# A change to a kernel

A Trainium2 kernel in Tile. Each change is traced through the code before it is run; then its result is given, and at the end why.

## The inputs

From the reference program:

~~~python
D_MODEL = 1024
BATCH = 1
SEQ = 512
DEPTH = 1
CHUNK = 64
Q_BLOCK = 128
HEAD_DIM = 64
N_HEADS_SB = 8
N_HEADS_FOX = 8
D_SB = N_HEADS_SB * HEAD_DIM
D_FOX = N_HEADS_FOX * HEAD_DIM
N_BRANCH = 2
IN_SIZES = (D_SB, D_SB, D_SB, D_SB,
            D_FOX, D_FOX, D_FOX, D_FOX,
            N_HEADS_FOX,
            N_BRANCH * D_MODEL)
D_IN = sum(IN_SIZES)
EPS = 1e-6
NEG_BIG = -1e30
N_MEM = 256
MIX_WIDTH = D_MODEL
DA_WIDTH = MIX_WIDTH // 2
CV_WIDTH = MIX_WIDTH - DA_WIDTH
DA_HEADS = 4
DA_VDIM = DA_WIDTH // DA_HEADS
DA_QKDIM = DA_VDIM // 2
ROT_DIM = DA_QKDIM // 4
ROPE_THETA = 500000.0
CV_KERNEL = 31
X_HEADS = 4
X_HEAD_DIM = D_MODEL // X_HEADS
D_FF = 2816
FFN_KERNEL = 3
Q_COLS = DA_HEADS * 2 * DA_QKDIM
K_COLS = DA_HEADS * 2 * DA_QKDIM
V_COLS = DA_HEADS * DA_VDIM
CV_COLS = 2 * CV_WIDTH
IN_COLS = Q_COLS + K_COLS + V_COLS + CV_COLS
_drawn_inputs = setup_inputs
def setup_inputs(seed=0):
    out = dict(first_inputs(seed))
    for name, value in second_inputs(seed + 1).items():
        if name != "x":
            out[name + "_2"] = value
    return out
def setup_inputs(seed=0):
    import zlib
    import numpy as np
    out = dict(_drawn_inputs(seed))
    spreads = {}
    factors = {'norm_g': 5.564,
     'b_gate': 8.0,
     'norm_mix_g_2': 3.1,
     'lam_q1_2': 8.0,
     'lam_k1_2': 2.839,
     'subln_g_2': 5.929,
     'cv_dw_b_2': 3.525,
     'cv_ln_g_2': 6.006,
     'cv_ln_b_2': 6.723,
     'norm_cross_g_2': 8.0,
     'norm_mem_g_2': 8.0,
     'norm_ffn_g_2': 3.988,
     'norm_final_g_2': 2.855}
    for name, (base, spread) in spreads.items():
        noise = np.random.default_rng([zlib.crc32(name.encode()), seed]).standard_normal(out[name].shape)
        drawn = base * np.exp(spread * noise) if base else spread * noise
        out[name] = __import__('jax').numpy.asarray(drawn.astype(out[name].dtype))
    for name, factor in factors.items():
        out[name] = (out[name] * factor).astype(out[name].dtype)
    return out
~~~

## The kernel

This version passes the check below. Parts that the changes do not touch are left out, as marked.

~~~python
from contextlib import ExitStack
import concourse.bass as bass
import concourse.tile as tile
from concourse import mybir
from concourse._compat import with_exitstack
F32 = mybir.dt.float32
F32R = mybir.dt.float32r
BF16 = mybir.dt.bfloat16
I32 = mybir.dt.int32
AF = mybir.ActivationFunctionType
ALU = mybir.AluOpType
AX = mybir.AxisListType
PSUM = bass.MemoryType.PSUM
DRAM = bass.MemoryType.DRAM
P = 128
T = 512
NT = 4
D = 1024
KD = 8
NM = 256
NF = 22
EPS = 1e-6
NEG = -1e30
LAM_INIT = 0.2
PI = 3.1415925
C2PI = (6.28125, 0.0019350051879882812, 3.019813448190689e-07)
CV_UNITS = 1
UNITS = {}
N_UNITS = 0
def _add(name, n):
    global N_UNITS
    UNITS[name] = N_UNITS
    N_UNITS += n
for _name, _n in (
    ("shift", 8), ("scale", 8), ("mgate", 8), ("va", 4), ("za", 4), ("zb", 4), ("qa", 4), ("ka", 4),
    ("wf", 1), ("vb", 4), ("qb", 4), ("kb", 4), ("g", 16), ("osb", 4), ("ofox", 4), ("wout", 8),
    ("u2", 8), ("cd", 4 * CV_UNITS), ("v2", 4), ("q2", 4), ("k2", 4), ("mk", 8), ("mv", 8), ("wo2c", 4), ("wo2a", 4), ("cq", 8), ("co", 8),
# ... lines 38 to 46 left out
for _name, _n in (
    ("c", 8), ("b_shift", 8), ("b_scale", 8), ("b_mgate", 8), ("norm_g", 8), ("b_gate", 16),
    ("final_g", 8), ("g_mix", 8), ("g_cross", 8), ("g_mem", 8), ("g_ffn", 8), ("g_final", 8),
    ("subln", 1), ("cv_b", 4), ("ln_g", 4), ("ln_b", 4), ("cv_w", 4 * 31), ("ffn_w", 44 * 3),
    ("b_forget", 1), ("m_hi", 1), ("m_lo", 1),
):
# ... lines 53 to 69 stand in the diff
HT_TAG = "z"
CP_BUFS = 6
# ... lines 72 to 79 stand in the diff
    pe, act, dve, pool = nc.tensor, nc.scalar, nc.vector, nc.gpsimd
    def f32(ap):
        return ap.bitcast(F32)
    const = ctx.enter_context(tc.tile_pool(name="const", bufs=1))
    wrp = ctx.enter_context(tc.tile_pool(name="wr", bufs=3))
    whp = ctx.enter_context(tc.tile_pool(name="wh", bufs=3))
    wlp = ctx.enter_context(tc.tile_pool(name="wl", bufs=3))
    hp = ctx.enter_context(tc.tile_pool(name="h", bufs=24))
    smp = ctx.enter_context(tc.tile_pool(name="small", bufs=2))
    dramp = ctx.enter_context(tc.tile_pool(name="dram", bufs=1, space=DRAM))
    ps = ctx.enter_context(tc.tile_pool(name="ps", bufs=1, space=PSUM))
    def ps_lin(n=T):
        return ps.tile([P, n], F32, tag="lin", bufs=3, name="lin")
    def ps_z():
        return psz.tile([P, T], F32, tag="z", bufs=3, name="z")
    def ps_pv():
        return psz.tile([P, T], F32, tag="pv", bufs=1, name="pv")
    def ps_sm():
        return ps.tile([P, T], F32, tag="sm", bufs=1, name="sm")
    def htile(dt=F32R):
        return hp.tile([P, T], dt, tag="h", name="h")
    def mm(o, lhsT, rhs, start, stop):
        pe.matmul(o, lhsT=lhsT, rhs=rhs, start=start, stop=stop, skip_group_check=True)
    def load(i, n=D):
        raw = wrp.tile([P, D], F32, tag="wr", name="wr")
        nc.sync.dma_start(out=raw[:, :n], in_=wts[i, :, :n])
        return raw
    lo_on = {"D": dve, "P": pool}
    lo_seq = ["D", 0]
# ... lines 109 to 111 left out
    def split(raw, n=D):
        hi = whp.tile([P, D], F32R, tag="wh", name="wh")
        lo = wlp.tile([P, D], F32R, tag="wl", name="wl")
        act.copy(out=hi[:, :n], in_=raw[:, :n])
        lo_engine().tensor_tensor(out=lo[:, :n], in0=raw[:, :n], in1=f32(hi[:, :n]), op=ALU.subtract)
        return hi, lo
    def unit(name, j, n=D):
        return split(load(UNITS[name] + j, n), n)
    def mm3(o, wh, wl, xh, xl, start, stop):
        mm(o, wh, xh, start, False)
        mm(o, wh, xl, False, False)
        mm(o, wl, xh, False, stop)
    def lin_k(o, w, off, xs, start=True, stop=True):
        wh, wl = w
        n = len(xs)
        for j, (xh, xl) in enumerate(xs):
            c = slice(off + j * P, off + (j + 1) * P)
            mm3(o, wh[:, c], wl[:, c], xh, xl, start and j == 0, stop and j == n - 1)
    def chunk(name, c, xs, ps_=None):
        o = (ps_ or ps_lin)()
        lin_k(o, unit(name, c), 0, xs)
        return o
    def tok(name, xs, parts=(0,), ps_=None):
        banks = {p: [o(), o()] for p, o in zip(parts, ps_ or [ps_lin] * len(parts))}
# ... lines 136 to 152 stand in the diff
        act.copy(out=hi, in_=src)
        dve.tensor_tensor(out=lo, in0=src, in1=f32(hi), op=ALU.subtract)
        return hi, lo
    def scaled_split(src, g):
        hi, lo = htile(), htile()
        act.activation(out=hi, in_=src, func=AF.Identity, scale=g)
        dve.scalar_tensor_tensor(out=lo, in0=src, scalar=g, in1=f32(hi), op0=ALU.mult, op1=ALU.subtract)
        return hi, lo
    vecs = const.tile([P, N_VEC], F32, name="vecs")
    idf = const.tile([P, P + 8], F32, name="idf")
    start = ExitStack()
    st = start.enter_context(tc.tile_pool(name="start", bufs=1))
    xt0 = st.tile([P, KD, T], F32, name="xt0")
    def V(name, j=0, n=1):
        o = VEC[name][0] + j
        return vecs[:, o:o + n]
# ... lines 169 to 171 left out
    ones = const.tile([P, P], F32, name="ones")
    warm = const.tile([P, 1], F32, name="warm")
    ident = idf[:, :P]
    freq = idf[:, P:]
# ... lines 176 to 178 left out
    mfox = const.tile([P, P], BF16, name="mfox")
    def col_sums(accs, ps_=None):
        o = (ps_ or ps_sm)()
        for a, acc in enumerate(accs):
            for i in range(NT):
                pe.matmul(o[:, a * NT + i:a * NT + i + 1], lhsT=acc[:, i * P:(i + 1) * P],
                          rhs=ones[:, 0:1], start=True, stop=True)
        return o[:, :len(accs) * NT]
# ... lines 187 to 190 left out
        dve.reciprocal(out=o, in_=t)
# ... lines 192 to 195 left out
    def rsq_bits(o, v, bank):
        w = o.shape[1]
        y = bank[:, 32:32 + w]
        t, g = (smp.tile([P, 16], F32, tag="rq" + n, name="rq")[:, :w] for n in "tg")
        dve.tensor_scalar(out=y.bitcast(I32), in0=v.bitcast(I32), scalar1=1, scalar2=None,
                          op0=ALU.arith_shift_right)
        dve.tensor_scalar(out=y.bitcast(I32), in0=y.bitcast(I32), scalar1=-1, scalar2=0x5F3759DF,
                          op0=ALU.mult, op1=ALU.add)
        dve.tensor_scalar(out=g, in0=v, scalar1=-0.5, scalar2=None, op0=ALU.mult)
        for n in range(3):
            dve.tensor_tensor(out=t, in0=y, in1=g, op=ALU.mult)
            dve.tensor_tensor(out=t, in0=t, in1=y, op=ALU.mult)
            dve.scalar_tensor_tensor(out=o if n == 2 else y, in0=t, scalar=1.5, in1=y, op0=ALU.add, op1=ALU.mult)
# ... lines 209 to 212 left out
    def bcast_mm(col, b, nt=NT, eng=dve):
        ch = smp.tile([P, NT], F32R, tag="bch", name="bch")
        cl = smp.tile([P, NT], F32R, tag="bcl", name="bcl")
        act.copy(out=ch[:, :nt], in_=col)
        eng.tensor_tensor(out=cl[:, :nt], in0=col, in1=f32(ch[:, :nt]), op=ALU.subtract)
        for i in range(nt):
            o = b[:, i * P:(i + 1) * P]
            mm(o, ch[:, i:i + 1].to_broadcast([P, P]), identr, i == 0, False)
            mm(o, cl[:, i:i + 1].to_broadcast([P, P]), identr, False, i == nt - 1)
    def bcast(col, o, nt=NT, eng=dve, ps_=None):
        b = (ps_ or ps_sm)()
        bcast_mm(col, b, nt, eng)
        act.copy(out=o, in_=b[:, :nt * P])
    def add_squares(acc, src, first, scale=1.0):
# ... lines 227 to 229 left out
            q = smp.tile([P, T], F32, tag="sq", name="sq")
# ... lines 231 to 234 left out
    mrc = const.tile([P, 2], F32, name="mrc")
    mrb = const.tile([P, NM], F32, name="mrb")
# ... lines 237 to 245 left out
        for _ in range(n):
# ... lines 247 to 249 left out
    def memory(j):
# ... lines 251 to 253 left out
        raws.append(raw)
        for a in range(2):
            hi, lo = htile(), htile()
            src = raw[:, a * T:(a + 1) * T]
            for e in range(2):
                k = 4 * j + 2 * a + e
                m = slice(e * NM, (e + 1) * NM)
                g = V("g_mem", k)
                act.activation(out=hi[:, m], in_=src[:, m], func=AF.Identity, scale=g)
                dve.scalar_tensor_tensor(out=lo[:, m], in0=src[:, m], scalar=g, in1=f32(hi[:, m]),
                                         op0=ALU.mult, op1=ALU.subtract)
                ms.append((hi[:, m], lo[:, m]))
    def memory_squares():
        for raw in raws:
            act.activation(out=raw, in_=raw, func=AF.Square)
        s = raws[0]
        pool.tensor_tensor(out=s, in0=s, in1=raws[1], op=ALU.add)
        pool.tensor_tensor(out=s[:, :T], in0=s[:, :T], in1=s[:, T:], op=ALU.add)
        pool.tensor_tensor(out=s[:, :NM], in0=s[:, :NM], in1=s[:, NM:T], op=ALU.add)
    def memory_norm():
        o = ps_sm()
# ... lines 275 to 281 stand in the diff
            raw_of[n] = load(UNITS["mk"] + n)
    def mem_split(n):
        if n < 16:
            lo_seq[:] = START_LO[n], -1
            split_of[n] = split(raw_of.pop(n))
            mem_load(n + 3)
    def mem_unit(n):
        wh, wl = split_of.pop(n)
        q = st.tile([P, T], F32, tag="kvo", bufs=3, name="kvo")
        if n < 8:
            o = ps_lin()[:, :NM]
            lin_k(o, (wh, wl), 0, ms)
            return lambda: (act.copy(out=q[:, :NM], in_=o),
                            nc.gpsimd.dma_start(out=kv_d[n // 4, :, (n % 4) * NM:(n % 4 + 1) * NM], in_=q[:, :NM]))
        h, kk = n // 2 - 4, n % 2
        if kk == 0:
            bank[0] = ps_lin()
        o = bank[0]
        for j in range(4):
            k = 4 * kk + j
            xh, xl = ms[k]
            c = slice(j * 256, (j + 1) * 256)
            for i in range(2):
                oo = o[:, i * 256:(i + 1) * 256]
# ... lines 306 to 326 left out
    def ada(i):
# ... lines 328 to 331 left out
        else:
            act.activation(out=gain[:, j:j + 1], in_=m, func=AF.Identity, scale=V("norm_g", j),
                           bias=gain0[:, j:j + 1])
# ... lines 335 to 351 left out
    E_ = mybir.EngineType
    with tc.manual_schedule(engines={E_.PE, E_.Activation, E_.DVE, E_.Pool, E_.SP}):
# ... lines 354 to 360 left out
        act.copy(out=identr, in_=ident)
# ... lines 362 to 377 left out
        for n in range(17):
            if n < 16:
                mem_split(n + 2)
            if n < len(ADA_LOADS):
                for _ in range(ADA_LOADS[n]):
                    ada_load()
            if n == 0:
                memory_squares()
            if 1 <= n <= 4:
                squares_x(2 * n - 2)
                squares_x(2 * n - 1)
# ... lines 389 to 401 stand in the diff
    csts = st.tile([P, D], F32, tag="ar", bufs=AR_BUFS, name="csts")
    nc.sync.dma_start(out=csts[:, :CST["sel"][0]], in_=cst[:, :CST["sel"][0]])
    dve.tensor_copy(out=identb, in_=ident)
    dve.tensor_copy(out=msb, in_=C("msb"))
    dve.tensor_copy(out=mfox, in_=C("mfox"))
    start.close()
    psz = ctx.enter_context(tc.tile_pool(name="psz", bufs=1, space=PSUM))
    ROWS = (((0, 0),), ((1, 0), (3, 384)), ((2, 0),))
    BW = (512, 512, 256)
    COLS = (((3, 0),), ((2, 0), (0, 384)), ((1, 0),))
    E, O = slice(0, 64), slice(64, 128)
    class Lows:
        def __init__(self, ap, n=2):
            self.t, self.n = [], 0
            for j in range(n):
                le, lo = (ap.tile([P, T], F32R, name=f"kl{j}{x}") for x in "eo")
                pool.memset(f32(le[O]), 0.0)
                pool.memset(f32(lo[E]), 0.0)
                self.t.append((le, lo))
        def next(self):
            self.n += 1
            return self.t[self.n % len(self.t)]
    def qk_tiles(ap, lows, n=8):
        return [ap.tile([P, T], F32R, tag="qk", bufs=n, name="qk") for _ in range(4)] + [lows.next()]
    def q_stack(o, scale, qe, qo):
        act.activation(out=qe[E], in_=o[E], func=AF.Copy, scale=scale)
        act.activation(out=qo[O], in_=o[O], func=AF.Copy, scale=scale)
        dve.scalar_tensor_tensor(out=qe[O], in0=o[E], scalar=scale, in1=f32(qe[E]), op0=ALU.mult, op1=ALU.subtract)
        dve.scalar_tensor_tensor(out=qo[E], in0=o[O], scalar=scale, in1=f32(qo[O]), op0=ALU.mult, op1=ALU.subtract)
    def k_stack(o, ke, ko, kl):
        act.copy(out=ke[E], in_=o[E])
        act.copy(out=ko[O], in_=o[O])
        nc.sync.dma_start(out=f32(ke[O]), in_=f32(ke[E]))
        nc.sync.dma_start(out=f32(ko[E]), in_=f32(ko[O]))
        dve.tensor_tensor(out=kl[0][E], in0=o[E], in1=f32(ke[E]), op=ALU.subtract)
        dve.tensor_tensor(out=kl[1][O], in0=o[O], in1=f32(ko[O]), op=ALU.subtract)
    def row_scores(zz, i, odd, qkt, mask, first, extra=None):
        qe, qo, ke, ko, kl = qkt
        q, k = (qo, ko) if odd else (qe, ke)
        t = slice(i * P, (i + 1) * P)
        mm(zz, q[:, t], k[:, i * P:], first, False)
        mm(zz, q[:, t], kl[odd][:, i * P:], False, False)
        if extra is not None:
            sel, f = extra
            mm(zz, sel, f[:, i * P:], False, False)
        mm(zz[:, :P], identb, mask, False, True)
    def transposed(pt, ap, ps_=ps_z):
        out_ = {}
        where = {i: (b, o) for b, parts in enumerate(ROWS) for i, o in parts}
        for b, parts in enumerate(COLS):
            z = ps_()
            for c, o in parts:
                for i in range(c + 1):
                    rb_, ro = where[i]
                    ro += (c - i) * P
                    pe.transpose(z[:, o + i * P:o + (i + 1) * P], pt[rb_][:, ro:ro + P], ident)
            hi = ap.tile([P, BW[b]], F32R, tag=f"th{b}", bufs=1, name="th")
            lo = ap.tile([P, BW[b]], F32R, tag=f"tl{b}", bufs=1, name="tl")
            split_sb(z[:, :BW[b]], hi, lo)
            for c, o in parts:
                w = (c + 1) * P
                out_[c] = (hi[:, o:o + w], lo[:, o:o + w])
        return out_
    def p_tiles(ap):
        return [ap.tile([P, BW[b]], F32, tag=f"p{b}", bufs=2, name="p") for b in range(3)]
    b1 = ExitStack()
    b1p = b1.enter_context(tc.tile_pool(name="b1", bufs=1))
    gp = b1.enter_context(tc.tile_pool(name="gp", bufs=1))
    selr = gp.tile([P, 8, P], F32R, name="selr")
    sels = wrp.tile([P, D], F32, tag="wr", name="wr")
# ... lines 472 to 479 left out
    def values(name, first=False):
        v = ap.tile([P, NT, 4, 4, 64], F32R, tag="v", name="v")
        if first:
            banks = tok(name, hs, (0, 1), (ps_z, ps_mixed))
        else:
            banks = tok(name, hs, (0,)) + tok(name, hs, (1,))
        for half in range(2):
# ... lines 487 to 496 left out
        t = ap.tile([P, T], F32, tag="zs", bufs=4, name="zs")
# ... lines 498 to 500 left out
    def qk(qn, kn, c):
        qe, qo, ke, ko, kl = qkt = qk_tiles(ap, lows)
# ... lines 503 to 505 left out
    def head_out(v, p, odd, tt, zs):
        pv = ps_pv()
# ... lines 508 to 514 left out
        act.copy(out=y[r], in_=pv[x])
        dve.tensor_tensor(out=y[r], in0=pv[r], in1=y[r], op=ALU.add)
        pool.tensor_tensor(out=zs[r], in0=zs[r], in1=y[r], op=ALU.mult)
    def stick_head(qkt, v, p, odd, zs):
        pt = p_tiles(ap)
        for b, parts in enumerate(ROWS):
# ... lines 521 to 533 left out
        head_out(v, p, odd, transposed(pt, ap), zs)
    ya = []
    nxt = qk("qa", "ka", 0)
    for p in range(4):
        cur = nxt
        if p == 0:
            va = values("va", True)
            lo_seq[:] = B1_LO, -1
        zs = silu("za", p)
        for odd in range(2):
            stick_head(cur, va, p, odd, zs)
        ya.append(split_sb(zs))
        if p < 3:
            nxt = qk("qa", "ka", p + 1)
    lamt = smp.tile([P, T], F32, tag="sq", name="lamt")
    nc.sync.dma_start(out=lamt[:, :256], in_=lam_v)
    lv = lamt[:, :256].rearrange("p (a b d) -> p a b d", a=2, b=2)
    lw = lamt[:, 256:384].rearrange("p (a d) -> p a d", a=2)
    dve.tensor_tensor(out=lw, in0=lv[:, :, 0], in1=lv[:, :, 1], op=ALU.mult)
    lams = smp.tile([P, 2], F32, tag="nm2", bufs=4, name="lams")
    dve.tensor_reduce(out=lams, in_=lw, axis=AX.X, op=ALU.add)
    act.activation(out=lams, in_=lams, func=AF.Exp)
# ... lines 556 to 561 stand in the diff
    ft = gp.tile([P, T], F32, tag="f", bufs=3, name="ft")
    fm = gp.tile([P, T], F32, tag="f", bufs=3, name="fm")
    nF = gp.tile([P, T], F32R, name="nF")
    dve.tensor_scalar(out=ft, in0=fp, scalar1=V("b_forget"), scalar2=None, op0=ALU.add)
    act.activation(out=fm, in_=ft, func=AF.Abs)
    act.activation(out=fm, in_=fm, func=AF.Exp, scale=-1.0)
    act.activation(out=fm, in_=fm, func=AF.Ln, bias=1.0)
    dve.scalar_tensor_tensor(out=ft, in0=ft, scalar=0.0, in1=fm, op0=ALU.min, op1=ALU.subtract)
# ... lines 570 to 573 left out
    act.copy(out=fh, in_=fm)
    dve.tensor_tensor(out=fm, in0=fm, in1=f32(fh), op=ALU.subtract)
    dve.tensor_scalar(out=fm, in0=fm, scalar1=V("m_lo"), scalar2=None, op0=ALU.mult)
    dve.scalar_tensor_tensor(out=nF, in0=f32(fh), scalar=V("m_hi"), in1=fm, op0=ALU.mult, op1=ALU.add)
    def gate_chunk(c):
        o = chunk("g", c, hs)
        t = gp.tile([P, T], F32, tag="gt", bufs=8, name="gt")
        act.activation(out=t, in_=o, func=AF.Sigmoid, bias=V("b_gate", c))
# ... lines 582 to 585 left out
        for kk in range(2):
# ... lines 587 to 606 left out
    def fox_head(qkt, v, p, odd, zs):
        pt = p_tiles(ap)
        for b, parts in enumerate(ROWS):
            z = ps_z()
            for i, o in parts:
                zz = z[:, o:o + T - i * P]
                row_scores(zz, i, odd, qkt, mfox, o == 0, (selr[:, 2 * p + odd], nF))
            for i, o in parts:
                zz = z[:, o:o + T - i * P]
                pp = pt[b][:, o:o + T - i * P]
                nm = smp.tile([P, 1], F32, tag="nm", bufs=4, name="nm")
                dve.reduce_max(out=nm, in_=zz, axis=AX.X, negate=True)
                sm = smp.tile([P, 1], F32, tag="smc", bufs=4, name="smc")
# ... lines 620 to 642 left out
    xr_st = ctx.enter_context(tc.tile_pool(name="xres", bufs=1, side="right"))
    xr = xr_st.tile([P, KD, T], F32, name="xr")
# ... lines 645 to 660 left out
    dve.tensor_tensor(out=gfm, in0=V("final_g", 0, KD), in1=V("g_mix", 0, KD), op=ALU.mult)
    nacc = xr_st.tile([P, 2, T], F32, name="nacc")
    us = []
    for c in range(KD):
        o = chunk("wout", c, merged)
        xc = xr[:, c]
        dve.scalar_tensor_tensor(out=xc, in0=o, scalar=mgate[:, c:c + 1], in1=xc, op0=ALU.mult, op1=ALU.add)
        us.append(scaled_split(xc, gfm[:, c:c + 1]))
        add_squares(nacc[:, 0], xc, c == 0)
        add_squares(nacc[:, 1], xc, c == 0, scale=V("final_g", c))
    b1.close()
    r1c = const.tile([P, NT], F32, name="r1c")
    r12c = const.tile([P, NT], F32, name="r12c")
    rb = xr_st.tile([P, 2, T], F32, name="rb")
    cs = col_sums([nacc[:, 0], nacc[:, 1]])
    t4 = const.tile([P, NT], F32, name="t4")
    t5 = const.tile([P, NT], F32, name="t5")
    dve.tensor_scalar(out=t4, in0=cs[:, 0:NT], scalar1=1.0 / D, scalar2=EPS, op0=ALU.mult, op1=ALU.add)
    dve.tensor_scalar(out=t5, in0=cs[:, NT:2 * NT], scalar1=1.0 / D, scalar2=None, op0=ALU.mult)
    dve.scalar_tensor_tensor(out=t5, in0=t4, scalar=EPS, in1=t5, op0=ALU.mult, op1=ALU.add)
    rsq_v(r12c, t5)
    bcast(r12c, rb[:, 0])
# ... lines 683 to 743 stand in the diff
            for a in range(2):
                act.activation(out=g[:, a, :, 16:], in_=og[:, a, :, 16:], func=AF.Copy,
                               scale=r12c[:, 2 * tp + a:2 * tp + a + 1])
            cb, sb_ = (t[:, 2 * tp:2 * tp + 2].unsqueeze(2).to_broadcast([P, 2, 4, 8]) for t in (cosb, sinb))
            ta, tb = (smp.tile([P, 2, 4, 8], F32, tag="ro" + x, bufs=1, name="ro") for x in "ab")
            t1, t2 = og[:, :, :, 0:8], og[:, :, :, 8:16]
            dve.tensor_tensor(out=ta, in0=t2, in1=sb_, op=ALU.mult)
            dve.tensor_tensor(out=tb, in0=t1, in1=sb_, op=ALU.mult)
            dve.tensor_tensor(out=t1, in0=t1, in1=cb, op=ALU.mult)
# ... lines 753 to 843 stand in the diff
            else:
# ... lines 845 to 869 stand in the diff
                qa = q
                continue
# ... lines 872 to 921 stand in the diff
            add_squares(nacc[:, 0], xc, c == 0)
    b2.close()
    rsq(r1c, col_sums([nacc[:, 0]]), D)
    bcast(r1c, rb[:, 0])
    b3 = ExitStack()
    b3p = b3.enter_context(tc.tile_pool(name="b3", bufs=1))
    kvs = []
    for i in range(4):
        raw = wrp.tile([P, D], F32, tag="wr", name="wr")
# ... lines 931 to 933 left out
        if i < 2:
            raw4 = raw.rearrange("p (k m) -> p k m", k=4)
            pool.tensor_tensor(out=raw4, in0=raw4, in1=mrb.unsqueeze(1).to_broadcast([P, 4, NM]), op=ALU.mult)
            act.copy(out=hi, in_=raw)
            pool.tensor_tensor(out=lo, in0=raw, in1=f32(hi), op=ALU.subtract)
        else:
            act.activation(out=hi, in_=raw, func=AF.Copy, scale=mrc[:, i - 2:i - 1])
            dve.scalar_tensor_tensor(out=lo, in0=raw, scalar=mrc[:, i - 2:i - 1], in1=f32(hi),
                                     op0=ALU.mult, op1=ALU.subtract)
        kvs.append((hi, lo))
# ... lines 944 to 953 left out
    def cross_head(h, qh):
        pt = b3p.tile([P, NT, NM], F32, tag="pt", bufs=2, name="pt")
        for tp in range(2):
            z = ps_z()
            for b in range(2):
                i = 2 * tp + b
                t = slice(i * P, (i + 1) * P)
                for a in range(2):
                    c = 2 * h + a
                    kh, kl = kvs[c // 4]
# ... lines 964 to 966 left out
            nm = smp.tile([P, 2], F32, tag="nm2", bufs=4, name="nm2")
# ... lines 968 to 970 left out
            for b in range(2):
                act.activation(out=pt[:, 2 * tp + b], in_=z3[:, b], func=AF.Exp, bias=nm[:, b:b + 1],
                               accum_out=sm[:, b:b + 1])
# ... lines 974 to 985 left out
        for a in range(2):
            pv = ps_pv()
            cc = slice(h * NM + a * P, h * NM + (a + 1) * P)
# ... lines 989 to 998 left out
    us = []
# ... lines 1000 to 1010 left out
    zs = []
# ... lines 1012 to 1015 left out
        return b4p.tile([P, T], F32R, tag="zz", bufs=2 * (NF - 4), name="zz")
# ... lines 1017 to 1033 left out
        zs.append(split_sb(a, hi=hi, lo=lo))
# ... lines 1035 to 1045 left out
    last = [unit("down", 3 * (KD - 1) + g, n * P) for g, n in enumerate(G3)]
    H = T // 2
    for half in range(2):
# ... lines 1049 to 1054 left out
        q = smp.tile([P, T], F32, tag="sq", name="sq")[:, :H]
        act.activation(out=q, in_=xc, func=AF.Square)
        cs = ps_sm()
# ... lines 1058 to 1065 left out
        act.copy(out=rbt, in_=b[:, :H])
# ... lines 1067 to 1078 left out
def _layout(i):
# ... lines 1080 to 1104 left out
    cd = np.zeros((4, CV_UNITS, P, 8, P), np.float32)
# ... lines 1106 to 1165 left out
def _build(arrays):
# ... lines 1167 to 1169 left out
    for name, a in arrays.items():
        ins[f"in_{name}"] = a
        args.append(nc.dram_tensor(f"in_{name}", a.shape, mybir.dt.from_np(a.dtype), kind="ExternalInput").ap())
    args.append(nc.dram_tensor("out_0", (D, T), F32, kind="ExternalOutput").ap())
# ... lines 1174 to 1182 left out
~~~

## The check

Each version is built for the chip and then run in the instruction-level simulator with its race detector on. The run must end, and the outputs must be finite and agree with the reference within bounds. A version can fail by a data race, a semaphore race, a deadlock, NaN or inf, wrong values, a read of memory that it has not written, or a refusal by the build. The simulator fills memory that was never written with NaN and refuses most reads of bytes that still belong to an earlier tile. Tile gives a tile its slot at its first write; tiles of one tag take their slots in the order in which the code first writes them, while other ready work may be reordered; a deadlock over slots is found when the kernel is built. The race detector takes semaphore waits and drains, with what follows from them, as order. Queue order serves between TensorE's matmuls and transposes, except in the row-tile case below; on another engine it does not order a compute instruction's write after an earlier compute instruction's read, whatever the distance. It also counts as data races, when nothing orders them, two engines on one PSUM bank and 32-partition quadrant, reads included; two matmuls from different row tiles of one tiling mode into one bank and quadrant; and two Pool instructions in which different Q7 cores both read or both write the same 16 partitions, the cores being counted from each operand's start partition. A wait on an engine's compute instruction covers its earlier compute instructions. Most reads of SBUF or PSUM bytes last written under another tensor's name are refused, padding included.

## Change 1, to the kernel above

~~~diff
--- before.py
+++ after.py
@@ -53,17 +53,17 @@
     _vadd(_name, _n)
 CST = {"ident": (0, 128), "freq": (128, 8), "msb": (136, 128), "mfox": (264, 128), "sel": (392, 1024)}
 N_CST = 1416
-START_LO = "DDPPDPPDPPDPPDPP"
+START_LO = "DDDDDDDDPDPDPPDP"
 AR_BUFS = 8
 ADA_LOADS = (2, 1, 1, 2, 1, 1, 2, 1, 1, 2, 1, 1)
 ADA_AT = (5, 5, 6, 7, 8, 8, 9, 10, 12, 12, 13, 14, 15, 15, 16, 16)
-NORM_AT = (8, 10)
+NORM_AT = (8, 11)
 B1_LO = "DP"
 B2_LO = "P"
 SPIN = (6, 8)
 DENSE_LO = "DP"
 FFN_LO = "DP"
-CONV_POOL = 9
+CONV_POOL = 8
 QK_BUFS = 6
 N_ZB = 3
 TR_TAG = "pv"
@@ -72,8 +72,12 @@
 END_POOL = ((1, 2, 3, 4, 5, 6), (2, 5))
 END_PAIRS = (0, 2, 4, 6)
 CQ_PS = "zlzlllll"
-GLU_LO = "PPD"
-MIX = "q0 u0 f0 u1 f1 v0 c0 c1 b0 u2 b1 q1 u3 c2 f2 c3 v1 l f3 b2 b3"
+BLOCKS = ("q2:0 q2:1 k2:0 k2:1 u2:0 u2:4 v2:0 v2:1 q2:2 q2:3 k2:2 k2:3 cd:0 u2:1 u2:5 v2:2 v2:3 cd:1 u2:2 u2:6 u2:3 "
+          "cd:2 u2:7 wo2a:0 wo2a:1 cd:3 wo2a:2 wo2a:3")
+AFTER = {4: "q0", 5: "k0", 6: "s0", 7: "t0 q1", 8: "x0 k1", 9: "v0 s1", 10: "n0 t1", 11: "o0 x1", 12: "v1 q2",
+         13: "n1 k2", 14: "o1 s2", 15: "t2 q3", 16: "x2 k3", 17: "v2 s3", 18: "n2 t3", 19: "o2 x3", 20: "v3",
+         21: "n3", 22: "o3", 26: "l0", 27: "l1"}
+FILL_V, FILL_P = 4, 3
 @with_exitstack
 def block_kernel(ctx, tc, wts, vec, c_row, lam_v, cst, x_t, mem_t, pos, out):
     nc = tc.nc
@@ -136,17 +140,21 @@
         for kk in range(2):
             for p in parts:
                 wh, wl = unit(name, 2 * p + kk)
-                for j in range(4):
-                    k = 4 * kk + j
-                    xh, xl = xs[k]
-                    c = slice(j * 256, (j + 1) * 256)
-                    for i in range(NT):
-                        o = banks[p][i // 2][:, (i % 2) * 256:(i % 2) * 256 + 256]
-                        t = slice(i * P, (i + 1) * P)
-                        mm(o, xh[:, t], wh[:, c], k == 0 and i % 2 == 0, False)
-                        mm(o, xh[:, t], wl[:, c], False, False)
-                        mm(o, xl[:, t], wh[:, c], False, k == 7)
+                tok_unit(banks[p], wh, wl, kk, xs)
         return [banks[p] for p in parts]
+    def tok_unit(banks, wh, wl, kk, xs):
+        for tp in range(2):
+            for j in range(4):
+                k = 4 * kk + j
+                xh, xl = xs[k]
+                c = slice(j * 256, (j + 1) * 256)
+                for a in range(2):
+                    i = 2 * tp + a
+                    o = banks[tp][:, a * 256:(a + 1) * 256]
+                    t = slice(i * P, (i + 1) * P)
+                    mm(o, xh[:, t], wh[:, c], k == 0 and a == 0, False)
+                    mm(o, xh[:, t], wl[:, c], False, False)
+                    mm(o, xl[:, t], wh[:, c], False, k == 7)
     def split_sb(src, hi=None, lo=None):
         hi = htile() if hi is None else hi
         lo = htile() if lo is None else lo
@@ -275,7 +283,6 @@
         for i in range(2):
             mm(o[:, i:i + 1], raws[0][:, i * P:(i + 1) * P], ones[:, 0:1], True, True)
         rsq(mrc, o[:, :2], D)
-        bcast(mrc, mrb, 2)
     raw_of, split_of, bank = {}, {}, [None]
     def mem_load(n):
         if n < 16:
@@ -389,13 +396,16 @@
             out_ = mem_unit(n) if n < 16 else lambda: None
             if n == NORM_AT[0]:
                 rsq(xrc, col_sums([xacc]), D)
+            if n == NORM_AT[0] + 1:
                 bcast_mm(xrc, xrb)
             if n == NORM_AT[1]:
                 memory_norm()
+            if n == NORM_AT[1] + 1:
+                bcast(mrc, mrb, 2)
             for i in range(16):
                 if ADA_AT[i] == n:
                     ada(i)
-                    if i % 2 and n > NORM_AT[0]:
+                    if i % 2 and n > NORM_AT[0] + 1:
                         while 2 * len(hs) < i:
                             token_h(len(hs))
             out_()
@@ -556,6 +566,34 @@
     nlam = const.tile([P, 1], F32, name="nlam")
     dve.tensor_tensor(out=nlam, in0=lams[:, 1:2], in1=lams[:, 0:1], op=ALU.subtract)
     dve.tensor_scalar(out=nlam, in0=nlam, scalar1=-LAM_INIT, scalar2=None, op0=ALU.add)
+    posi = smp.tile([P, NT], I32, tag="posi", bufs=1, name="posi")
+    nc.sync.dma_start(out=posi, in_=pos)
+    posf = smp.tile([P, NT], F32, tag="posf", bufs=1, name="posf")
+    dve.tensor_copy(out=posf, in_=posi)
+    ang = smp.tile([P, NT, 8], F32, tag="ang", bufs=1, name="ang")
+    rk = smp.tile([P, NT, 8], F32, tag="rk", bufs=1, name="rk")
+    rkh = smp.tile([P, NT, 8], F32, tag="rkh", bufs=1, name="rkh")
+    cosb = const.tile([P, NT, 8], F32, name="cosb")
+    sinb = const.tile([P, NT, 8], F32, name="sinb")
+    for i in range(NT):
+        dve.tensor_scalar(out=ang[:, i], in0=freq, scalar1=posf[:, i:i + 1], scalar2=None, op0=ALU.mult)
+    MAGIC = 12582912.0
+    def ts(o, i, a, op):
+        dve.tensor_scalar(out=o, in0=i, scalar1=a, scalar2=None, op0=op)
+    ts(rk, ang, 0.15915494309189535, ALU.mult)
+    ts(rk, rk, MAGIC, ALU.add)
+    ts(rk, rk, -MAGIC, ALU.add)
+    ts(rkh, rk, MAGIC * 2048.0, ALU.add)
+    ts(rkh, rkh, -MAGIC * 2048.0, ALU.add)
+    dve.tensor_tensor(out=rk, in0=rk, in1=rkh, op=ALU.subtract)
+    for cc in C2PI:
+        for kk in (rkh, rk):
+            dve.scalar_tensor_tensor(out=ang, in0=kk, scalar=-cc, in1=ang, op0=ALU.mult, op1=ALU.add)
+    dve.tensor_scalar(out=ang, in0=ang, scalar1=-PI, scalar2=PI, op0=ALU.max, op1=ALU.min)
+    act.activation(out=sinb, in_=ang, func=AF.Sin)
+    act.activation(out=cosb, in_=ang, func=AF.Abs)
+    dve.tensor_scalar(out=cosb, in0=cosb, scalar1=-1.0, scalar2=1.5707963267948966, op0=ALU.mult, op1=ALU.add)
+    act.activation(out=cosb, in_=cosb, func=AF.Sin)
     wfh, wfl = unit("wf", 0)
     fp = ps_lin()
     lin_k(fp, (wfh, wfl), 0, hs)
@@ -683,61 +721,57 @@
     rsq_v(r1c, t4)
     r1b = ps_pv()
     bcast_mm(r1c, r1b)
-    for c in range(KD):
-        dve.scalar_tensor_tensor(out=xr[:, c], in0=xr[:, c], scalar=V("final_g", c), in1=r1b,
-                                 op0=ALU.mult, op1=ALU.mult)
     b2 = ExitStack()
     b2p = b2.enter_context(tc.tile_pool(name="b2", bufs=1))
     lo_seq[:] = B2_LO, -1
     PADW = T + 30
-    cps = {}
-    def glu(c):
-        cp = b2p.tile([P, PADW], F32, tag="cp", bufs=CP_BUFS, name="cp")
-        pool.memset(cp[:, T:], 0.0)
-        oa = chunk("u2", c, us)
-        ob = chunk("u2", 4 + c, us)
-        sg = b2p.tile([P, T], F32, tag="cpr", bufs=2, name="sg")
-        dve.tensor_tensor(out=cp[:, :T], in0=oa, in1=rb[:, 0], op=ALU.mult)
-        dve.tensor_tensor(out=sg, in0=ob, in1=rb[:, 0], op=ALU.mult)
-        act.activation(out=sg, in_=sg, func=AF.Sigmoid)
-        pool.tensor_tensor(out=cp[:, :T], in0=cp[:, :T], in1=sg, op=ALU.mult)
-        cps[c] = cp
-    posi = b2p.tile([P, NT], I32, name="posi")
-    nc.sync.dma_start(out=posi, in_=pos)
-    posf = b2p.tile([P, NT], F32, name="posf")
-    dve.tensor_copy(out=posf, in_=posi)
-    ang = b2p.tile([P, NT, 8], F32, name="ang")
-    rk = b2p.tile([P, NT, 8], F32, name="rk")
-    rkh = b2p.tile([P, NT, 8], F32, name="rkh")
-    cosb = b2p.tile([P, NT, 8], F32, name="cosb")
-    sinb = b2p.tile([P, NT, 8], F32, name="sinb")
-    for i in range(NT):
-        dve.tensor_scalar(out=ang[:, i], in0=freq, scalar1=posf[:, i:i + 1], scalar2=None, op0=ALU.mult)
-    MAGIC = 12582912.0
-    def ts(o, i, a, op):
-        dve.tensor_scalar(out=o, in0=i, scalar1=a, scalar2=None, op0=op)
-    ts(rk, ang, 0.15915494309189535, ALU.mult)
-    ts(rk, rk, MAGIC, ALU.add)
-    ts(rk, rk, -MAGIC, ALU.add)
-    ts(rkh, rk, MAGIC * 2048.0, ALU.add)
-    ts(rkh, rkh, -MAGIC * 2048.0, ALU.add)
-    dve.tensor_tensor(out=rk, in0=rk, in1=rkh, op=ALU.subtract)
-    for cc in C2PI:
-        for kk in (rkh, rk):
-            dve.scalar_tensor_tensor(out=ang, in0=kk, scalar=-cc, in1=ang, op0=ALU.mult, op1=ALU.add)
-    dve.tensor_scalar(out=ang, in0=ang, scalar1=-PI, scalar2=PI, op0=ALU.max, op1=ALU.min)
-    act.activation(out=sinb, in_=ang, func=AF.Sin)
-    act.activation(out=cosb, in_=ang, func=AF.Abs)
-    dve.tensor_scalar(out=cosb, in0=cosb, scalar1=-1.0, scalar2=1.5707963267948966, op0=ALU.mult, op1=ALU.add)
-    act.activation(out=cosb, in_=cosb, func=AF.Sin)
+    cps, gates = {}, {}
     for t in (cosb, sinb):
-        for i in range(NT):
-            dve.tensor_scalar(out=t[:, i], in0=t[:, i], scalar1=r12c[:, i:i + 1], scalar2=None, op0=ALU.mult)
+        dve.tensor_tensor(out=t, in0=t, in1=r12c.unsqueeze(2).to_broadcast([P, NT, 8]), op=ALU.mult)
     sg8 = b2p.tile([P, 1], F32, name="sg8")
     dve.tensor_scalar(out=sg8, in0=V("subln"), scalar1=1.0 - LAM_INIT, scalar2=None, op0=ALU.mult)
-    def rotated(name, half):
-        res = []
-        for tp, o in enumerate(tok(name, us, (half,))[0]):
+    v2h = b2p.tile([P, NT, T], F32R, name="v2h")
+    v2l = b2p.tile([P, NT, T], F32R, name="v2l")
+    lows2 = Lows(b2p, 1)
+    cacc, y2c, y2a = [], [], []
+    csum = nacc[:, 1]
+    lns = {}
+    fill_v, fill_p = [], []
+    def fill(n, q=fill_v):
+        for _ in range(min(n, len(q))):
+            q.pop(0)()
+    for c in range(KD):
+        fill_v.append(lambda c=c: dve.scalar_tensor_tensor(
+            out=xr[:, c], in0=xr[:, c], scalar=V("final_g", c), in1=r1b, op0=ALU.mult, op1=ALU.mult))
+    def names():
+        for b in BLOCKS.split():
+            n, j = b.split(":")
+            yield n, int(j)
+    blocks = list(names())
+    raw_of, split_of, banks = {}, {}, {}
+    def block_load(i):
+        if i < len(blocks):
+            raw_of[i] = load(UNITS[blocks[i][0]] + blocks[i][1])
+    def block_split(i):
+        if i < len(blocks):
+            split_of[i] = split(raw_of.pop(i))
+            block_load(i + 3)
+    def projected(name, half, kk, w):
+        if kk == 0:
+            banks[name] = ps_lin(), ps_lin()
+        tok_unit(banks[name], *w, kk, us)
+        if kk == 0:
+            return
+        for tp, o in enumerate(banks.pop(name)):
+            if name == "v2":
+                for a in range(2):
+                    i = 2 * tp + a
+                    oo = o[:, a * 256:(a + 1) * 256]
+                    s = (slice(None), i, slice(half * 256, half * 256 + 256))
+                    act.activation(out=v2h[s], in_=oo, func=AF.Copy, scale=r12c[:, i:i + 1])
+                    dve.scalar_tensor_tensor(out=v2l[s], in0=oo, scalar=r12c[:, i:i + 1], in1=f32(v2h[s]),
+                                             op0=ALU.mult, op1=ALU.subtract)
+                continue
             qs = htile(F32).rearrange("p (a b) -> p a b", a=2)
             og = o.rearrange("p (a g d) -> p a g d", a=2, d=64)
             g = qs.rearrange("p a (g d) -> p a g d", d=64)
@@ -753,91 +787,34 @@
             dve.tensor_tensor(out=t2, in0=t2, in1=cb, op=ALU.mult)
             dve.tensor_tensor(out=g[:, :, :, 0:8], in0=t1, in1=ta, op=ALU.subtract)
             dve.tensor_tensor(out=g[:, :, :, 8:16], in0=t2, in1=tb, op=ALU.add)
-            res.append(qs)
-        return res
-    def head_t(qs, a):
-        z = {"z": ps_z, "lin": ps_lin, "pv": ps_pv}[HT_TAG]()
-        for i in range(NT):
-            pe.transpose(z[:, i * P:(i + 1) * P], qs[i // 2][:, i % 2, a * P:(a + 1) * P], ident)
-        return z
-    v2h = b2p.tile([P, NT, T], F32R, name="v2h")
-    v2l = b2p.tile([P, NT, T], F32R, name="v2l")
-    def values2(half):
-        for tp, o in enumerate(tok("v2", us, (half,))[0]):
-            for a in range(2):
-                i = 2 * tp + a
-                oo = o[:, a * 256:(a + 1) * 256]
-                s = (slice(None), i, slice(half * 256, half * 256 + 256))
-                act.activation(out=v2h[s], in_=oo, func=AF.Copy, scale=r12c[:, i:i + 1])
-                dve.scalar_tensor_tensor(out=v2l[s], in0=oo, scalar=r12c[:, i:i + 1], in1=f32(v2h[s]),
-                                         op0=ALU.mult, op1=ALU.subtract)
-    lows2 = Lows(b2p, 1)
-    def diff_front(h, qs, ks):
-        qe, qo, ke, ko, kl = qkt = qk_tiles(b2p, lows2, QK_BUFS)
-        q_stack(head_t(qs, h % 2), 0.125, qe, qo)
-        k_stack(head_t(ks, h % 2), ke, ko, kl)
-        pt, pq = ([b2p.tile([P, BW[b]], F32, tag=f"p{b}", bufs=4, name="p") for b in range(3)] for _ in range(2))
-        s0 = smp.tile([P, NT], F32, tag="s0", name="s0")
-        for b, parts in enumerate(ROWS):
-            if BW[b] <= 256:
-                z = ps_z()
-                zs = [z[:, :256], z[:, 256:]]
-            else:
-                zs = [ps_z(), ps_z()]
-            for m in (1, 0):
-                for i, o in parts:
-                    row_scores(zs[m][:, o:o + T - i * P], i, m, qkt, mfox, o == 0 and (m == 1 or BW[b] > 256))
-            for i, o in parts:
-                n = slice(o, o + T - i * P)
-                nm = smp.tile([P, 2], F32, tag="nm2", bufs=4, name="nm2")
-                s_ = smp.tile([P, 1], F32, tag="smc", bufs=4, name="smc")
-                for m in (1, 0):
-                    dve.reduce_max(out=nm[:, m:m + 1], in_=zs[m][:, n], axis=AX.X, negate=True)
-                    if m:
-                        act.activation(out=pq[b][:, n], in_=zs[1][:, n], func=AF.Exp, bias=nm[:, 1:2], accum_out=s_)
-                    else:
-                        act.activation(out=zs[0][:, n], in_=zs[0][:, n], func=AF.Exp, bias=nm[:, 0:1],
-                                       accum_out=s0[:, i:i + 1])
-                dve.reciprocal(out=s_, in_=s_)
-                dve.tensor_scalar(out=s_, in0=s_, scalar1=s0[:, i:i + 1], scalar2=nlam, op0=ALU.mult, op1=ALU.mult)
-                dve.scalar_tensor_tensor(out=pt[b][:, n], in0=pq[b][:, n], scalar=s_, in1=zs[0][:, n],
-                                         op0=ALU.mult, op1=ALU.add)
-        return h, pt, s0
-    def diff_back(h, pt, s0):
-        tt = transposed(pt, b2p, {"z": ps_z, "lin": ps_lin, "pv": ps_pv}[TR_TAG])
-        pv = ps_pv()
-        for c in (3, 2, 1, 0):
-            hc = slice(h * P, (h + 1) * P)
-            mm3(pv[:, :(c + 1) * P], v2h[:, c, hc], v2l[:, c, hc], tt[c][0], tt[c][1], c == 3, c == 0)
-        ah = b2p.tile([P, T], F32, tag="at", bufs=2, name="ah")
-        aq = smp.tile([P, T], F32, tag="sq", name="aq")
-        act.activation(out=aq, in_=pv, func=AF.Square)
-        act.copy(out=ah, in_=pv)
-        act.activation(out=s0, in_=s0, func=AF.Square, scale=EPS ** 0.5)
+            rows_of.setdefault((name, half), []).append(qs)
+    rows_of = {}
+    def glu(j, w):
+        c = j % 4
         o = ps_lin()
-        cs = col_sums([aq], lambda: o)
-        v = o[:, 16:16 + NT]
-        dve.scalar_tensor_tensor(out=v, in0=cs, scalar=1.0 / P, in1=s0, op0=ALU.mult, op1=ALU.add)
-        rsq_bits(s0, v, o)
-        b = ps_lin()
-        bcast_mm(s0, b)
-        dve.tensor_tensor(out=b, in0=ah, in1=b, op=ALU.mult)
-        return scaled_split(b, sg8)
-    cacc, csum = [], []
-    NPE = 8 * CV_UNITS
-    def conv(c):
+        lin_k(o, w, 0, us)
+        if j < 4:
+            cp = cps[c] = b2p.tile([P, PADW], F32, tag="cp", bufs=CP_BUFS, name="cp")
+            pool.memset(cp[:, T:], 0.0)
+            dve.tensor_tensor(out=cp[:, :T], in0=o, in1=rb[:, 0], op=ALU.mult)
+            return
         cp = cps[c]
+        sg = b2p.tile([P, T], F32, tag="cpr", bufs=2, name="sg")
+        dve.tensor_tensor(out=sg, in0=o, in1=rb[:, 0], op=ALU.mult)
+        act.activation(out=sg, in_=sg, func=AF.Sigmoid)
+        pool.tensor_tensor(out=cp[:, :T], in0=cp[:, :T], in1=sg, op=ALU.mult)
+        xs = tuple(b2p.tile([P, PADW], F32R, tag=t, bufs=1, name=t) for t in ("cph", "cpl"))
+        gates[c] = split_sb(cp, *xs)
+    def conv(c, w):
+        cp = cps[c]
+        xh, xl = gates.pop(c)
         def tap(j):
             return cp[:, 30 - j:30 - j + T], V("cv_w", c * 31 + j)
-        xh, xl = (b2p.tile([P, PADW], F32R, tag=t, bufs=1, name=t) for t in ("cph", "cpl"))
-        split_sb(cp, xh, xl)
+        fill(99)
         cz = ps_sm()
-        for g in range(CV_UNITS):
-            lin_k(cz, unit("cd", CV_UNITS * c + g), 0,
-                  [(xh[:, 30 - j:30 - j + T], xl[:, 30 - j:30 - j + T]) for j in range(8 * g, 8 * g + 8)],
-                  start=g == 0, stop=g == CV_UNITS - 1)
+        lin_k(cz, w, 0, [(xh[:, 30 - j:30 - j + T], xl[:, 30 - j:30 - j + T]) for j in range(8)])
         cb_ = (rb[:, 1], nacc[:, 0])[c % 2]
-        for j in range(31 - CONV_POOL, 31):
+        def pool_tap(j):
             x_, w_ = tap(j)
             if j == 31 - CONV_POOL:
                 act.activation(out=cb_, in_=x_, func=AF.Identity, scale=w_, bias=V("cv_b", c))
@@ -845,25 +822,30 @@
                 pr = b2p.tile([P, T], F32, tag="cpr", bufs=2, name="cpr")
                 act.activation(out=pr, in_=x_, func=AF.Copy, scale=w_)
                 pool.tensor_tensor(out=cb_, in0=cb_, in1=pr, op=ALU.add)
-        for j in range(NPE, 31 - CONV_POOL):
+        def vector_tap(j):
             x_, w_ = tap(j)
             dve.scalar_tensor_tensor(out=cz, in0=x_, scalar=w_, in1=cz, op0=ALU.mult, op1=ALU.add)
-        ca = b2p.tile([P, PADW], F32, tag="cp", bufs=CP_BUFS, name="ca")[:, :T]
-        dve.tensor_tensor(out=ca, in0=cz, in1=cb_, op=ALU.add)
-        cacc.append(ca)
-        if c == 1:
-            csum.append(nacc[:, 1])
-            pool.tensor_tensor(out=csum[0], in0=cacc[0], in1=ca, op=ALU.add)
-        elif c == 2:
-            pool.tensor_tensor(out=csum[0], in0=csum[0], in1=ca, op=ALU.add)
-    y2c = []
-    def layer_norm():
-        lmean = ps_lin()
-        pe.matmul(lmean, lhsT=ones, rhs=csum[0], start=True, stop=False)
-        pe.matmul(lmean, lhsT=ones, rhs=cacc[3], start=False, stop=True)
-        lvar = ps_lin()
+        def last():
+            fill(99, fill_p)
+            ca = b2p.tile([P, PADW], F32, tag="cp", bufs=CP_BUFS, name="ca")[:, :T]
+            dve.tensor_tensor(out=ca, in0=cz, in1=cb_, op=ALU.add)
+            cacc.append(ca)
+            if c == 1:
+                pool.tensor_tensor(out=csum, in0=cacc[0], in1=ca, op=ALU.add)
+            elif c == 2:
+                pool.tensor_tensor(out=csum, in0=csum, in1=ca, op=ALU.add)
+        fill_p.extend(lambda j=j: pool_tap(j) for j in range(31 - CONV_POOL, 31))
+        fill_v.extend(lambda j=j: vector_tap(j) for j in range(8, 31 - CONV_POOL))
+        fill_v.append(last)
+    def norm_mean():
+        o = lns["mean"] = ps_lin()
+        pe.matmul(o, lhsT=ones, rhs=csum, start=True, stop=False)
+        pe.matmul(o, lhsT=ones, rhs=cacc[3], start=False, stop=True)
+    def norm_squares():
+        lvar = lns["var"] = ps_lin()
         for c in range(4):
-            dve.scalar_tensor_tensor(out=cacc[c], in0=lmean, scalar=-1.0 / T, in1=cacc[c], op0=ALU.mult, op1=ALU.add)
+            dve.scalar_tensor_tensor(out=cacc[c], in0=lns["mean"], scalar=-1.0 / T, in1=cacc[c],
+                                     op0=ALU.mult, op1=ALU.add)
             q = b2p.tile([P, T], F32, tag="cpr", bufs=2, name="cpr")
             act.activation(out=q, in_=cacc[c], func=AF.Square)
             if c % 2 == 0:
@@ -872,50 +854,135 @@
             pool.tensor_tensor(out=qa, in0=qa, in1=q, op=ALU.add)
             for i in range(NT):
                 mm(lvar[:, i:i + 1], qa[:, i * P:(i + 1) * P], ones[:, 0:1], c == 1 and i == 0, c == 3)
-        muc = b2p.tile([P, NT], F32, name="muc")
+        muc = lns["r"] = b2p.tile([P, NT], F32, name="muc")
         rsq(muc, lvar[:, :NT], T)
+    def norm_out():
         lr = ps_lin()
-        bcast_mm(muc, lr)
+        bcast_mm(lns["r"], lr)
         for c in range(4):
             dve.tensor_tensor(out=cacc[c], in0=cacc[c], in1=lr, op=ALU.mult)
             act.activation(out=cacc[c], in_=cacc[c], func=AF.Silu, scale=V("ln_g", c), bias=V("ln_b", c))
             y2c.append(split_sb(cacc[c]))
-    qk_of, fronts, heads = {}, {}, {}
-    for step in MIX.split():
-        n = int(step[1:] or 0)
-        new_lo = GLU_LO if step[0] == "u" else B2_LO
-        if new_lo != lo_seq[0]:
-            lo_seq[:] = new_lo, -1
-        if step[0] == "u":
-            glu(n)
-        elif step[0] == "q":
-            qk_of[n] = rotated("q2", n), rotated("k2", n)
-        elif step[0] == "v":
-            values2(n)
-        elif step[0] == "f":
-            fronts[n] = diff_front(n, *qk_of[n // 2])
-        elif step[0] == "b":
-            heads[n] = diff_back(*fronts[n])
-        elif step[0] == "c":
-            conv(n)
-        elif step[0] == "l":
-            layer_norm()
-    y2a = [heads[h] for h in range(4)]
+    heads = [{} for _ in range(4)]
+    def head_t(h, name):
+        z = (ps_pv if h % 2 else ps_z)()
+        qs, a = rows_of[name, h // 2], h % 2
+        for i in range(NT):
+            pe.transpose(z[:, i * P:(i + 1) * P], qs[i // 2][:, i % 2, a * P:(a + 1) * P], ident)
+        return z
+    def step_q(h):
+        d = heads[h]
+        d["q"] = [b2p.tile([P, T], F32R, tag="qk", bufs=QK_BUFS, name="qk") for _ in range(2)]
+        q_stack(head_t(h, "q2"), 0.125, *d["q"])
+    def step_k(h):
+        d = heads[h]
+        d["k"] = [b2p.tile([P, T], F32R, tag="qk", bufs=QK_BUFS, name="qk") for _ in range(2)] + [lows2.next()]
+        k_stack(head_t(h, "k2"), *d["k"])
+        d["pt"], d["pq"] = ([b2p.tile([P, BW[b]], F32, tag=f"p{b}", bufs=4, name="p") for b in range(3)]
+                            for _ in range(2))
+        d["s0"] = smp.tile([P, NT], F32, tag="s0", name="s0")
+    def rows(h, bs):
+        d = heads[h]
+        pt, pq, s0, qkt = d["pt"], d["pq"], d["s0"], d["q"] + d["k"]
+        zz = {}
+        for b in bs:
+            if BW[b] <= 256:
+                z = ps_z()
+                zz[b] = z[:, :256], z[:, 256:]
+            else:
+                zz[b] = ps_z(), ps_z()
+            for m in (1, 0):
+                for i, o in ROWS[b]:
+                    row_scores(zz[b][m][:, o:o + T - i * P], i, m, qkt, mfox, o == 0 and (m == 1 or BW[b] > 256))
+        small = {}
+        for b in bs:
+            for i, o in ROWS[b]:
+                n = slice(o, o + T - i * P)
+                nm = smp.tile([P, 2], F32, tag="nm2", bufs=4, name="nm2")
+                s_ = small[i] = smp.tile([P, 1], F32, tag="smc", bufs=4, name="smc")
+                for m in (1, 0):
+                    dve.reduce_max(out=nm[:, m:m + 1], in_=zz[b][m][:, n], axis=AX.X, negate=True)
+                    if m:
+                        act.activation(out=pq[b][:, n], in_=zz[b][1][:, n], func=AF.Exp, bias=nm[:, 1:2], accum_out=s_)
+                    else:
+                        act.activation(out=zz[b][0][:, n], in_=zz[b][0][:, n], func=AF.Exp, bias=nm[:, 0:1],
+                                       accum_out=s0[:, i:i + 1])
+        fill(2 if len(bs) == 1 else 1)
+        for b in bs:
+            for i, o in ROWS[b]:
+                n, s_ = slice(o, o + T - i * P), small[i]
+                dve.reciprocal(out=s_, in_=s_)
+                dve.tensor_scalar(out=s_, in0=s_, scalar1=s0[:, i:i + 1], scalar2=nlam, op0=ALU.mult, op1=ALU.mult)
+                dve.scalar_tensor_tensor(out=pt[b][:, n], in0=pq[b][:, n], scalar=s_, in1=zz[b][0][:, n],
+                                         op0=ALU.mult, op1=ALU.add)
+    def step_x(h):
+        heads[h]["tt"] = transposed(heads[h]["pt"], b2p)
+    def step_v(h):
+        d = heads[h]
+        tt, pv = d["tt"], ps_pv()
+        for c in (3, 2, 1, 0):
+            hc = slice(h * P, (h + 1) * P)
+            mm3(pv[:, :(c + 1) * P], v2h[:, c, hc], v2l[:, c, hc], tt[c][0], tt[c][1], c == 3, c == 0)
+        d["ah"] = b2p.tile([P, T], F32, tag="at", bufs=2, name="ah")
+        d["aq"] = smp.tile([P, T], F32, tag="sq", name="aq")
+        act.activation(out=d["aq"], in_=pv, func=AF.Square)
+        act.copy(out=d["ah"], in_=pv)
+        act.activation(out=d["s0"], in_=d["s0"], func=AF.Square, scale=EPS ** 0.5)
+    def step_n(h):
+        d = heads[h]
+        o = ps_lin()
+        cs = col_sums([d["aq"]], lambda: o)
+        v = o[:, 16:16 + NT]
+        dve.scalar_tensor_tensor(out=v, in0=cs, scalar=1.0 / P, in1=d["s0"], op0=ALU.mult, op1=ALU.add)
+        rsq_bits(d["s0"], v, o)
+    def step_o(h):
+        d = heads[h]
+        b = ps_lin()
+        bcast_mm(d["s0"], b)
+        dve.tensor_tensor(out=b, in0=d["ah"], in1=b, op=ALU.mult)
+        y2a.append(scaled_split(b, sg8))
+    def out_a(j, w):
+        for b in range(2):
+            c = 2 * j + b
+            o = ps_lin()
+            lin_k(o, w, b * 512, y2a)
+            dve.tensor_tensor(out=xr[:, c], in0=o, in1=xr[:, c], op=ALU.add)
+    steps = {"q": step_q, "k": step_k, "s": lambda h: rows(h, (0,)), "t": lambda h: rows(h, (1, 2)), "x": step_x,
+             "v": step_v, "n": step_n, "o": step_o}
+    norm = (norm_mean, norm_squares, norm_out)
+    with tc.manual_schedule(engines={E_.PE, E_.Activation, E_.DVE, E_.Pool}):
+        for i in range(3):
+            block_load(i)
+        block_split(0)
+        block_split(1)
+        for i, (name, j) in enumerate(blocks):
+            block_split(i + 2)
+            w = split_of.pop(i)
+            if name == "u2":
+                glu(j, w)
+            elif name == "cd":
+                conv(j, w)
+            elif name == "wo2a":
+                fill(99)
+                out_a(j, w)
+            else:
+                projected(name, j // 2, j % 2, w)
+            for st_ in AFTER.get(i, "").split():
+                if st_[0] == "l":
+                    norm[int(st_[1])]()
+                else:
+                    steps[st_[0]](int(st_[1]))
+            fill(FILL_V)
+            fill(FILL_P, fill_p)
+        norm_out()
     lo_seq[:] = DENSE_LO, -1
+    us = []
     for j in range(4):
         w = unit("wo2c", j)
         for b in range(2):
             c = 2 * j + b
             o = ps_lin()
             lin_k(o, w, b * 512, y2c)
-            dve.tensor_tensor(out=xr[:, c], in0=o, in1=xr[:, c], op=ALU.add)
-    us = []
-    for j in range(4):
-        w = unit("wo2a", j)
-        for b in range(2):
-            c = 2 * j + b
-            o = ps_lin()
-            lin_k(o, w, b * 512, y2a)
             xc = xr[:, c]
             dve.tensor_tensor(out=xc, in0=o, in1=xc, op=ALU.add)
             us.append(scaled_split(xc, V("g_cross", c)))
~~~

### Trace

1. Hunks in order.
- Constants: `START_LO`, `NORM_AT`, `CONV_POOL=8`; `MIX` becomes `BLOCKS`, `AFTER`, `FILL_V`, `FILL_P`.
- `tok`: inner loops move to `tok_unit`, token pair outermost (two banks).
- Start phase: `bcast(mrc, mrb, 2)` and `bcast_mm(xrc, xrb)` each move one trip after their statistics (`sm` bank, `xrb`); the `token_h` guard moves too.
- Rotary tables move from `b2p` to branch 1: `smp` tags posi, posf, ang, rk, rkh; `const` cosb, sinb.
- `xr` scaling is deferred into `fill_v`, reading `r1b` (tag `pv`).
- Block 2 becomes a manual schedule over tags lin, z, pv, sm, h, qk, p0-2, th/tl, cp, cpr, cph/cpl, wr/wh/wl.
- `wo2a` now precedes `wo2c`; `us` comes from `wo2c`.

2. `tok_unit`: does the new order break accumulation? Bank `tp` gets its `first_mm` at `k == 0 and a == 0`; a=1 then writes columns 256-511 with clear bits and overwrites. No second start enters that bank at kk=1, since k is then 4..7. The Trainium skill's PSUM page states this idiom for disjoint columns of one bank. Sums are complete at k=7.

3. Start phase. n=8 runs `rsq(xrc, ...)`, n=9 `bcast_mm(xrc, xrb)`. Could `token_h` read `xrb` first? It needs odd i and n > 9; `ADA_AT[5]` is 8, `ADA_AT[7]` is 10, so its first call is at n=10, after the write. `memory_norm` at 11 takes `sm`, and `rsq` empties it; `bcast` at 12 takes it again, inside the 17 trips. Does `raws` held one trip longer exhaust a tag? The `ar` tag is full with ada loads (n=6: 10 loaded, 2 used, 8 slots; n=11: 16 less 8), and `wr` has its 3 weights in flight, so `raws` is in neither; its tile line is left out. `mrb` and `mrc` are first read in b3. `START_LO` has 16 characters for n 0..15.

4. Rotary block. `freq` is a slice of `idf`, loaded long before; `posi` is written by its DMA and converted by `dve.tensor_copy`. cosb and sinb live in `const`, so `b1.close()` does not free them. The product with `r12c.unsqueeze(2).to_broadcast([P, NT, 8])` comes after `rsq_v(r12c, t5)`, and all its operands are SBUF with matching shapes. Growth is about 256 bytes of `const` and some 400 of `smp`; small, and b2 loses the same tiles.

5. Block indices: q2 0,1; k2 2,3; u2:0 4, u2:4 5; v2 6,7; q2 8,9; k2 10,11; cd:0 12; u2:1 13, u2:5 14; v2 15,16; cd:1 17; u2:2 18, u2:6 19, u2:3 20; cd:2 21; u2:7 22; wo2a 23,24; cd:3 25; wo2a 26,27. Four engines follow program order, so a cycle needs a tile whose slot is freed only by a later access. The main tags are tested for that.

6. Weights. Loads 0-2, then splits 0 and 1. Trip i splits i+2, so i, i+1, i+2 hold three `wh`/`wl` slots; the slot needed was last read by block i-1's matmuls, earlier on PE. `raw` i+5 takes the slot that split i+2 just read. The last trips stop at `if i < len(blocks)`. Closes.

7. Tag `lin`, 3 slots. `projected` with kk=0 keeps two across a block. Steps after those blocks: after 8, x0 and k1 (z, pv); after 10, `n0` takes the third and frees it through `rsq_bits`; after 6 and 15, s0 and t2 q3 take none. Late, `mean` is held from l0 (26) to l1 (27), beside one `out_a` bank or `lvar`. Never more than 3.

8. Tags `z` (3) and `pv` (1). `rows(h, (1, 2))` takes two z for b=1 and one for b=2: exactly 3, all read before the next step asks. Does the `fill(1)` between the exponentials and their readers take a z? Its taps use `cz` in `sm`; no. `r1b` holds `pv` until eight `fill_v` lambdas run: four after block 0, four after block 1. The next `pv` is q1 after block 7. Each later pv (k1, v0, v1, q3, k3...) is read out within its step.

9. Tag `sm`, 1 slot: `cz`. It is held until `last`. `conv` calls `fill(99)` before the new `ps_sm()`, so the old one ends first. Does anything else take `sm` meanwhile? `step_n` passes `lambda: o`, `step_o` uses `ps_lin`, and the norm steps use lin. Closes.

10. Taps: PE 0-7, `range(8, 23)` on DVE, `range(23, 31)` through ACT and Pool: 31 in all. j=23 writes `cb_` with the bias first. `last` drains `fill_p` before reading `cb_`. After cd:0 the 16 `fill_v` entries go 4, 4, 6, then the rest at 15. The lambdas bind j, and c through the call frame. conv 2 reuses `rb[:, 1]` after conv 0's `last`.

11. Tag `cp`, 6 slots: first writes cp0, cp1, ca0, cp2, then ca1 and cp3, then ca2, ca3. ca2 reuses cp0, whose readers (conv 0) ended by block 15; ca3 reuses cp1. `cph`/`cpl`, 1 slot: u2:5 at 14 after cd:0 at 12; u2:6 at 19 after cd:1 at 17; u2:7 at 22 after cd:2 at 21. `cpr`: qa and q occupy two; c=2's tile waits for Pool's earlier add, the last read of c=1's `q`. All backward.

12. Tag `h`, 24 slots. `us` holds 16; q/k half 0 adds 4, dead after q1 (7) and k1 (8). q2 half 1 at block 9 and k2 half 1 at 11 give 20; o0 makes 22, o1 (14) makes 24, full. q3 (15) and k3 (16) free 4; o2 (19) gives 22, o3 (22) gives 24. `us` is last read at block 22; `y2c` then adds 8. After `wo2a` the y2a tiles are dead, so `y2c` 8 plus new `us` 16 is 24. It fits exactly.

13. Heads: does each step find its operands? s0 at 6 after q0, k0; x0 at 8 after t0 (7); v0 at 9 after v2:1 (7); v2 at 17 after v2:3 (16); q2 at 12 after block 9; k2 at 13 after block 11; o3 at 22 before wo2a:0 at 23, so `y2a` has four entries. `qk`, 6 slots: k1 takes two of head 0's slots, last read by t0. `lows2` has one pair: k1 (8) after t0, k2 (13) after t1 (10), k3 (16) after t2 (15). `s0`, 2 slots: s2 (14) after o0 (11); s3 (17) after o1, in the same list as s2 but earlier. `smc`: three live of four. `th`: x1 (11) after v0 (9). `p`: four slots, two heads.

14. Score flags: for b=2, m=1 starts the bank and m=0 writes the other half without start, as the PSUM page allows. `in1=zz[b][0]` and `in1=cz` are the single PSUM tensor input of their VectorE instructions. Pool touches only SBUF.

15. Tail: `fill(99)` at block 26 appends `cacc[3]` before l0 reads it; csum got c=2 by block 23. `out_a` adds to the scaled `xr`, and the `wo2c` loop adds once more, so each term enters once.

16. Weighed: no slot wait points forward and no operand lacks a writer. The tightest access is the `h` tag at exactly 24, closed by q/k half 0 ending at block 8 and `us` ending at block 22. What is left is the omitted start-phase lines. The forecast is a pass.

Verdict before the run: it passes the check (chance of passing: 83 in 100).

### Result

The version passed the check.

## Why change 1 passed

A near version deadlocked:

~~~text
DeadlockException: Deadlock detected!
Tile sm_6847 (needed by I-6848, InstMatmult from kernel.py::106) is waiting for a slot of tag 'sm' (without tag= or offset=, a tile's tag is its name) of pool 'ps' (bufs=1); all of that tag's slots are held by sm_6508.
Tile wr_6923 (needed by I-6924, InstDMACopy from kernel.py::109) is waiting for a slot of tag 'wr' (without tag= or offset=, a tile's tag is its name) of pool 'wr' (bufs=3); all of that tag's slots are held by wr_6699, wr_6790, wr_6845.
[cut]
~~~

From that version to this one:

~~~diff
--- before.py
+++ after.py
@@ -78,5 +78,5 @@
          13: "n1 k2", 14: "o1 s2", 15: "t2 q3", 16: "x2 k3", 17: "v2 s3", 18: "n2 t3", 19: "o2 x3", 20: "v3",
          21: "n3", 22: "o3", 26: "l0", 27: "l1"}
-FILL_V, FILL_P = 3, 3
+FILL_V, FILL_P = 4, 3
 @with_exitstack
 def block_kernel(ctx, tc, wts, vec, c_row, lam_v, cst, x_t, mem_t, pos, out):
@@ -811,4 +811,5 @@
         def tap(j):
             return cp[:, 30 - j:30 - j + T], V("cv_w", c * 31 + j)
+        fill(99)
         cz = ps_sm()
         lin_k(cz, w, 0, [(xh[:, 30 - j:30 - j + T], xl[:, 30 - j:30 - j + T]) for j in range(8)])
~~~

The riskiest place is `cz`, the only slot of tag `sm` (`bufs=1`). Each conv leaves 16 entries in `fill_v`: 15 vector taps and `last`, which makes the final read of `cz`.

In the near version, `FILL_V` is 3. From cd:1 at block 17, s3 takes 2 and the block 3, leaving 11. Block 18, with one more from t3, leaves 7; block 19 leaves 4; block 20 leaves 1. That entry is conv 1's `last`. At cd:2 (block 21) PE therefore stops at the first matmul into the new `cz`, likely `sm_6847` against `sm_6508`. `n3` follows before the block's `fill(FILL_V)`: its `col_sums` sit behind that matmul on PE, and DVE waits for them ahead of `last`. This closes the cycle under the block's fixed program order. The `wr` wait is likely downstream.

With `FILL_V` at 4 the same queue runs 10, 5, 1, 0, so `last` is issued by the end of block 20. `fill(99)` before `cz = ps_sm()` guarantees this whatever the count; at these constants the queue is already empty at every conv. Either edit alone should suffice (not run).

The deciding rule is the one-slot tag in the code with the wait the message reports: under a fixed program order, a slot's last reader must be issued ahead of anything on its own engine that waits on the tile replacing it. The near version gave no program, so nothing reached a chip.

The trace in hindsight. Step 9 decided it: "`conv` calls `fill(99)` before the new `ps_sm()`, so the old one ends first" names the very line that the near version lacks. Step 10's drain count of 4, 4, 6 and the rest at 15 recounts correctly for conv 0; the tighter conv 1 was not counted.

Step 11 is false in one order: "then ca1 and cp3". cp3 is first written by `glu` in block 20, and ca1 by the `fill` ending that block. ca2 and ca3 still reuse cp0 and cp1.

Step 16 calls `h` "the tightest access"; the near version shows `sm` failing by one queue entry.

Step 3's "`mrb` and `mrc` are first read in b3" holds for `mrb` only: `bcast(mrc, mrb, 2)` already reads `mrc` in trip 12, after `memory_norm` has written it in trip 11, so nothing breaks.

Step 3's tag for `raws` rested on left-out lines; the pass settles that no build deadlock arises there.

To carry over. When readers of a one-slot PSUM tile are deferred into a queue under a fixed schedule, count the queue at each new allocation of that tag, and check that the last reader is issued before any work that waits on the new tile.
